# Token-major final normalisation for the first three output blocks of the last tile

A Trainium2 kernel in raw Bass, reviewed for correctness before it was run.

## The reference

~~~python
import jax, jax.numpy as jnp
from jax import lax
import numpy as np
D_MODEL = 1024
BATCH = 1
SEQ = 2048
DEPTH = 1
DEC_BATCH = 8
DEC_SEQ = 4
PAST_LEN = 16384
PAGE_SIZE = 128
W_A = D_MODEL // 2
HGRN_EXPAND = 128
H_A = W_A // HGRN_EXPAND
DK = HGRN_EXPAND
DV = W_A // H_A
CHUNK = 32
W_B = D_MODEL // 2
POOL_WINDOWS = (2, 4, 8, 16)
N_POOL_GROUPS = len(POOL_WINDOWS)
G_B = W_B // N_POOL_GROUPS
POOL_BUF = max(POOL_WINDOWS) - 1
D_IN = 4 * W_A + 2 * W_B + 2 * D_MODEL
EPS = 1e-6
kernel_name = 'hgrn2_pool_gated_hybrid_step'
def _rmsnorm(x, g):
    x32 = x.astype(jnp.float32)
    y = x32 * lax.rsqrt(jnp.mean(x32 * x32, axis=-1, keepdims=True) + EPS)
    return (y * g.astype(jnp.float32)).astype(x.dtype)
def _hgrn2_chunked(q, k, v, logf, s0):
    B, T, H, _ = q.shape
    C = CHUNK if T >= CHUNK else T
    n = -(-T // C)
    pad = n * C - T
    def to_chunks(a):
        a = jnp.pad(a, ((0, 0), (0, pad), (0, 0), (0, 0)))
        return a.reshape(B, n, C, H, a.shape[-1]).transpose(1, 0, 3, 2, 4)
    qc, kc, vc, gc = to_chunks(q), to_chunks(k), to_chunks(v), to_chunks(logf)
    causal = jnp.tril(jnp.ones((C, C), dtype=bool))
    def step(S, blk):
        qb, kb, vb, gb = blk
        b = jnp.cumsum(gb, axis=2)
        ref = b[:, :, C // 2:C // 2 + 1]
        b_last = b[:, :, C - 1:C]
        scores = jnp.einsum('bhtd,bhsd->bhts', qb * jnp.exp(b - ref), kb * jnp.exp(ref - b))
        scores = jnp.where(causal, scores, 0.0)
        o = (jnp.einsum('bhts,bhsv->bhtv', scores, vb)
             + jnp.einsum('bhtd,bhdv->bhtv', qb * jnp.exp(b), S))
        S = (jnp.exp(b_last[:, :, 0])[..., None] * S
             + jnp.einsum('bhsd,bhsv->bhdv', kb * jnp.exp(b_last - b), vb))
        return S, o
    S, o = lax.scan(step, s0, (qc, kc, vc, gc))
    o = o.transpose(1, 0, 3, 2, 4).reshape(B, n * C, H, -1)[:, :T]
    return o, S
def _multiscale_pool(u, buf, pos0):
    B, T, _ = u.shape
    u32 = u.astype(jnp.float32)
    ext = jnp.concatenate([buf.astype(jnp.float32), u32], axis=1)
    cs = jnp.concatenate([jnp.zeros((B, 1, W_B), jnp.float32), jnp.cumsum(ext, axis=1)], axis=1)
    pos = pos0 + jnp.arange(T)
    outs = []
    for gi, w in enumerate(POOL_WINDOWS):
        lo, hi = gi * G_B, (gi + 1) * G_B
        s = cs[:, POOL_BUF + 1:POOL_BUF + 1 + T, lo:hi] - cs[:, POOL_BUF + 1 - w:POOL_BUF + 1 - w + T, lo:hi]
        cnt = jnp.minimum(pos + 1, w).astype(jnp.float32)
        outs.append(s / cnt[None, :, None])
    return jnp.concatenate(outs, axis=-1) - u32
def _layer(x, s0, buf0, pos0, lb, norm_g, w_in, hgrn_norm_g, w_proj_a, w_pool, pool_scale, w_proj_b, w_out):
    B, T, _ = x.shape
    dt = x.dtype
    h = _rmsnorm(x, norm_g)
    z = h @ w_in
    q, f, i, g_a, u, g_b, m_a, m_b = jnp.split(
        z, np.cumsum([W_A, W_A, W_A, W_A, W_B, W_B, D_MODEL]).tolist(), axis=-1)
    fgate = lb + (1.0 - lb) * jax.nn.sigmoid(f.astype(jnp.float32))
    logf = jnp.log(fgate)
    kin = 1.0 - fgate
    qf = jax.nn.silu(q.astype(jnp.float32)) * (DK ** -0.5)
    hd = lambda a: a.reshape(B, T, H_A, -1)
    o, s_new = _hgrn2_chunked(hd(qf), hd(kin), hd(i.astype(jnp.float32)), hd(logf), s0)
    o = _rmsnorm(o, hgrn_norm_g) * jax.nn.silu(hd(g_a.astype(jnp.float32)))
    y_a = o.reshape(B, T, W_A).astype(dt) @ w_proj_a
    pooled = _multiscale_pool(u, buf0, pos0).reshape(B, T, N_POOL_GROUPS, G_B)
    mixed = jnp.einsum('btgc,gcd->btgd', pooled, w_pool.astype(jnp.float32)).reshape(B, T, W_B)
    yb = mixed * pool_scale.astype(jnp.float32) * jax.nn.silu(g_b.astype(jnp.float32))
    y_b = yb.astype(dt) @ w_proj_b
    merged = jax.nn.sigmoid(m_a) * y_a + jax.nn.sigmoid(m_b) * y_b
    out = x + merged @ w_out
    new_buf = jnp.concatenate([buf0.astype(dt), u], axis=1)[:, -POOL_BUF:]
    return out, s_new, new_buf
def setup_inputs(seed: int = 0) -> dict:
    key = jax.random.key(seed)
    ks = jax.random.split(key, 14)
    nrm = lambda k, s: jax.random.normal(k, s, jnp.float32)
    return {
        'x_prompt': nrm(ks[0], (BATCH, SEQ, D_MODEL)),
        'x_sample': nrm(ks[1], (DEC_BATCH, DEC_SEQ, D_MODEL)),
        'state_hgrn': 0.5 * nrm(ks[2], (DEPTH, DEC_BATCH, H_A, DK, DV)),
        'state_pool': nrm(ks[3], (DEPTH, DEC_BATCH, POOL_BUF, W_B)),
        'norm_g': 1.0 + 0.02 * nrm(ks[4], (DEPTH, D_MODEL)),
        'w_in': nrm(ks[5], (DEPTH, D_MODEL, D_IN)) * D_MODEL ** -0.5,
        'lb_logits': 0.1 * nrm(ks[6], (DEPTH + 1, W_A)),
        'hgrn_norm_g': 1.0 + 0.02 * nrm(ks[7], (DEPTH, DV)),
        'w_proj_a': nrm(ks[8], (DEPTH, W_A, D_MODEL)) * W_A ** -0.5,
        'w_pool': nrm(ks[9], (DEPTH, N_POOL_GROUPS, G_B, G_B)) * G_B ** -0.5,
        'pool_scale': 1.0 + 0.1 * nrm(ks[10], (DEPTH, W_B)),
        'w_proj_b': nrm(ks[11], (DEPTH, W_B, D_MODEL)) * W_B ** -0.5,
        'w_out': nrm(ks[12], (DEPTH, D_MODEL, D_MODEL)) * D_MODEL ** -0.5,
        'final_norm_g': 1.0 + 0.02 * nrm(ks[13], (D_MODEL,)),
    }
def reference(x_prompt, x_sample, state_hgrn, state_pool, norm_g, w_in, lb_logits, hgrn_norm_g,
              w_proj_a, w_pool, pool_scale, w_proj_b, w_out, final_norm_g):
    lbs = jnp.cumsum(jax.nn.softmax(lb_logits.astype(jnp.float32), axis=0), axis=0)
    yp, ys = x_prompt, x_sample
    hp, pp, hs, ps = [], [], [], []
    for l in range(DEPTH):
        s0p = jnp.zeros((BATCH, H_A, DK, DV), jnp.float32)
        b0p = jnp.zeros((BATCH, POOL_BUF, W_B), x_prompt.dtype)
        yp, s_p, b_p = _layer(yp, s0p, b0p, 0, lbs[l], norm_g[l], w_in[l], hgrn_norm_g[l],
                              w_proj_a[l], w_pool[l], pool_scale[l], w_proj_b[l], w_out[l])
        ys, s_s, b_s = _layer(ys, state_hgrn[l].astype(jnp.float32), state_pool[l], PAST_LEN, lbs[l],
                              norm_g[l], w_in[l], hgrn_norm_g[l], w_proj_a[l], w_pool[l],
                              pool_scale[l], w_proj_b[l], w_out[l])
        hp.append(s_p.astype(state_hgrn.dtype)); pp.append(b_p.astype(state_pool.dtype))
        hs.append(s_s.astype(state_hgrn.dtype)); ps.append(b_s.astype(state_pool.dtype))
    y_prompt = _rmsnorm(yp, final_norm_g)
    y_sample = _rmsnorm(ys, final_norm_g)
    return (y_prompt, y_sample, jnp.stack(hp), jnp.stack(pp), jnp.stack(hs), jnp.stack(ps))
_drawn_inputs = setup_inputs
def setup_inputs(seed=0):
    import zlib
    import numpy as np
    out = dict(_drawn_inputs(seed))
    spreads = {}
    factors = {}
    for name, (base, spread) in spreads.items():
        noise = np.random.default_rng([zlib.crc32(name.encode()), seed]).standard_normal(out[name].shape)
        drawn = base * np.exp(spread * noise) if base else spread * noise
        out[name] = __import__('jax').numpy.asarray(drawn.astype(out[name].dtype))
    for name, factor in factors.items():
        out[name] = (out[name] * factor).astype(out[name].dtype)
    return out
~~~

## The kernel before

This version passed the check below.

Parts that the change does not touch are left out, as marked.

~~~python
from contextlib import ExitStack
import numpy as np
import concourse.bass as bass
from concourse import mybir
F32 = mybir.dt.float32
F32R = mybir.dt.float32r
U32 = mybir.dt.uint32
ALU = mybir.AluOpType
ACT = mybir.ActivationFunctionType
P = 128
D = 1024
KD = D // P
SEQ = 2048
NB, NT = 8, 4
SAMPLE = NB * NT
T = 416
TILES = (SEQ + SAMPLE) // T
H = 4
G = 4
CHUNK = 32
NG = 3
PT = T - SAMPLE
BUF = 15
WINDOWS = (2, 4, 8, 16)
EPS = 1e-6
QSCALE = float(P) ** -0.5
RAW = 2
RING = 4
AHEAD = RING - 1
EARLY = 4
WARM = 4
FIRST = EARLY + 2
UNITS = [(kind, h) for h in range(H) for kind in "fqig"]
# ... lines 34 to 39 left out
NU = len(UNITS)
SLOT = {u: s for s, u in enumerate(UNITS)}
ACCS = []
for _kind, _i in UNITS:
    ACCS += [("ya", _i), ("yb", _i)] if _kind == "y" else [(_kind, _i)]
NA = len(ACCS)
ACC = {a: n for n, a in enumerate(ACCS)}
NZ = 4
LAST_ACC = [ACC[("yb", i)] if kind == "y" else ACC[(kind, i)] for kind, i in UNITS]
MIX_SLOT = {22: 0, 23: 1, 25: 2, 26: 3}
MEANS_SPLIT = {19 + 2 * g: g for g in range(G)}
XSQ_SLOT = {28 + 2 * k: k for k in range(KD)}
XNORM = 46
H_SLOT = {47 + k: k for k in range(KD)}
SCALED = [(kind, i) for kind, i in UNITS if kind in ("f", "q", "g", "b", "ma", "mb")]
# ... lines 55 to 64 left out
        B4_USES.append(("xssq", 0))
B5_USES.append(("yssq", 0))
C_NG, C_GN, C_PS, C_FG, C_LB = 0, 8, 9, 13, 21
C_N = 29
Y_ORDER = [k for _, k in sorted([(4 * h + 13, h) for h in range(H)]
                                + [(s + 0.5, 4 + g) for s, g in MIX_SLOT.items()])]
MASKS = 24
SMASKS = 10
ZEROED = 9
LN_EXP = "natural_log_exp_and_others"
LB_STEPS = 8
KJ = 4
DQ, DG, DR0, DR1, DK, C_FAC = 0, 4, 5, 8, 10, 14
LOWER, UPPER = slice(0, P // 2), slice(P // 2, P)
TAIL = [slice(0, T // 2), slice(T // 2, T)]
RC_FIRST = G + 1
YNORM = 4
SPLIT_SOONER = [4 * _h + 5 for _h in range(H)]
OUTPUT_SLOT = (5, 6, 7, 9)
def step_kernel(nc, xT, w_all, consts, w_pool, s_in, buf_in, yT, sp_out, pp_out, ss_out, ps_out):
    with ExitStack() as ctx:
        start = (int(nc.sbuf_base) + 63) // 64 * 64
        top = [start]
        def put(name, shape, dt=F32, at=None, parts=P):
            size = 4 * int(np.prod(shape))
            if at is None:
                at = top[0]
                top[0] += (size + 31) // 32 * 32
            return nc.alloc_sbuf_tensor_at(name, [parts, *shape], dt, offset=at)
        def region(size):
            at = top[0]
            top[0] += (size + 31) // 32 * 32
            return at
        B = 4 * T
        BS = (B + 255) // 256 * 256
# ... lines 100 to 108 left out
        pads = [h_at + k * BS + B for k in range(2 * KD)]
        def pad(name, shape):
            assert 4 * int(np.prod(shape)) <= BS - B
            return put(name, shape, F32, pads.pop())
# ... lines 113 to 138 left out
        gA = [put(f"gA{i}", [T], F32, r3 + a * B) for i, a in enumerate((0, 2, 4))]
        gB = [put(f"gB{i}", [T], F32, r3 + a * B) for i, a in enumerate((1, 3, 5))]
        mA = [put(f"mA{i}", [T], F32, r3 + (6 + i) * B) for i in range(2)]
        mB = [put(f"mB{i}", [T], F32, r3 + (8 + i) * B) for i in range(2)]
        s_all = put("s_all", [4, P], F32, r3)
        h0 = [put(f"h0_{k}", [T], F32, r3 + k * B) for k in range(KD)]
        bg_own = region(B)
        bg = [put("bg0", [T], F32, bg_own), put("bg1", [T], F32, r3 + 4 * B), put("bg2", [T], F32, r3 + 5 * B)]
        pa = put("pa", [BUF + T], F32, r3 + 6 * B)
        pb = put("pb", [BUF + T], F32, r3 + 6 * B + 1728)
        pooled = [put(f"pooled{i}", [T], F32, r3 + 6 * B + 3456 + i * B) for i in range(2)]
        h32 = [put(f"h32_{i}", [T], F32, r3 + (4 + i) * B) for i in range(2)]
        ysq = [put(f"ysq{i}", [T], F32, r3 + i * B) for i in range(2)]
        yacc = put("yacc", [T], F32, r3 + 6 * B)
        yrs = put("yrs", [T], F32, r3 + 8 * B)
        xsq_at = region(2 * B)
        xsq = [put(f"xsq{i}", [T], F32, xsq_at + i * B) for i in range(2)]
        xacc_at = region(B)
        xacc = put("xacc", [T], F32, xacc_at)
        sqh_at = region(B)
        sqh = put("sqh", [T], F32R, sqh_at)
        sql = {n: put(f"sql_{n}", [T], F32R, at) for n, at in (("head", hg[names.index("osq")]), ("y", r3 + 6 * B))}
        xrs = xsq[0]
        xr_at = region(KD * B)
        xres = put("xres", [KD, T], F32, xr_at)
        s0 = [put(f"s0_{i}", [NB, P], F32, at) for i, at in enumerate((r3 + 4 * 4 * P, y_at + (KD + 5) * BS))]
        snew = [put(f"snew{i}", [NB, P], F32, at) for i, at in enumerate((r3 + 4 * B, xr_at + 4 * NB * P))]
        ktm_at = region(4 * 4 * P)
        ktm = put("ktm", [4, P], F32, ktm_at)
        ks = put("ks", [P], F32R, ktm_at + 3 * 4 * P)
        so_at = [r3 + 7 * B, xr_at + 2 * 4 * NB * P]
# ... lines 170 to 191 left out
        EXT = BUF + T
# ... lines 193 to 216 left out
        Z = [ctx.enter_context(nc.psum_tensor(f"Z{i}", [P, 512], F32)) for i in range(NZ)]
        B4, B5, B6, B7 = [ctx.enter_context(nc.psum_tensor(f"B{i}", [P, 512], F32)) for i in range(4, 8)]
        k_mem = nc.dram_tensor("k_blocks", (T, P), F32, kind="Internal").ap()
        v_mem = nc.dram_tensor("v_blocks", (T, P), F32, kind="Internal").ap()
        def sem(name):
            return ctx.enter_context(nc.semaphore(name))
# ... lines 223 to 242 left out
        lb_made, zeroed, ptmp_made = sem("lb_made"), sem("zeroed"), sem("ptmp_made")
        wph_made, wplo_made, pmh_made, pml_made = sem("wph_made"), sem("wplo_made"), sem("pmh_made"), sem("pml_made")
        x0_summed, scaled, tail_read = sem("x0_summed"), sem("scaled"), sem("tail_read")
        kj_made, dq_made = sem("kj_made"), sem("dq_made")
        kt_made, k_kept, ktm_landed = sem("kt_made"), sem("k_kept"), sem("ktm_landed")
        v_scaled, v_kept, vtm_landed = sem("v_scaled"), sem("v_kept"), sem("vtm_landed")
        ssplit, xsplit, ysplit = sem("ssplit"), sem("xsplit"), sem("ysplit")
        halves_added, xfolded, yfolded = sem("halves_added"), sem("xfolded"), sem("yfolded")
        ssplit_hi, xsplit_hi, ysplit_hi = sem("ssplit_hi"), sem("xsplit_hi"), sem("ysplit_hi")
        k_made, win_made, merged = sem("k_made"), sem("win_made"), sem("merged")
        xacc_made, yacc_made, masks = sem("xacc_made"), sem("yacc_made"), sem("masks")
        smasks, so_done, so_made, kh_made, split_k, split_v = (sem("smasks"), sem("so_done"), sem("so_made"), sem("kh_made"),
                                                               sem("split_k"),
                                                      sem("split_v"))
        tail_made, tail_squared, tail_summed = sem("tail_made"), sem("tail_squared"), sem("tail_summed")
        z_read = [sem(f"z_read{i}") for i in range(NZ)]
        b4_read, b5_read = sem("b4_read"), sem("b5_read")
        def first(t):
            return t == 0
        def rows(g, j):
            r = 3 - j if g == 1 else j
            return slice(r * CHUNK, (r + 1) * CHUNK)
        def nth(t, per, i):
            return t * per + (i + 1)
        def acc_ready(t, kind, i):
            return nth(t, NA, ACC[(kind, i)])
        def z_bank(kind, i):
            return Z[ACC[(kind, i)] % NZ]
        def z_sem(kind, i):
            return z_read[ACC[(kind, i)] % NZ]
        def z_done(t, kind, i):
            return nth(t, NA // NZ, ACC[(kind, i)] // NZ)
        def b4_done(t, use, h):
            return nth(t, len(B4_USES), B4_USES.index((use, h))) + 1
        def b5_done(t, use, h):
# ... lines 278 to 300 left out
        def _(sp):
            for i in range(4):
                sp.dma_start(xin[:, 2 * i:2 * i + 2, :], xT[0, :, 2 * i:2 * i + 2, :]).then_inc(x0_landed[i], 16)
                if i == 0:
                    sp.dma_start(cst[:], consts).then_inc(cst_landed, 16)
                if i == 0:
                    sp.dma_start(wraw[0][:], w_all[0]).then_inc(w_landed[0], 16)
            sp.dma_start(wraw[1][:], w_all[1]).then_inc(w_landed[1], 16)
            for n in range(RAW, EARLY):
                sp.dma_start(wraw0[n - RAW][:], w_all[n]).then_inc(w0_landed[n - RAW], 16)
            sp.dma_start(wpl[:], w_pool).then_inc(wpl_landed, 16)
            for n in range(EARLY, FIRST):
                sp.wait_ge(wlo_made, n - EARLY + 1)
                sp.dma_start(wraw[n % RAW][:], w_all[n]).then_inc(w_landed[n % RAW], 16)
            def tile(t, last):
                for s in range(NU):
# ... lines 317 to 325 left out
                    if (n < NU or not last) and not (first(t) and n < FIRST):
                        sp.wait_ge(wlo_made, nth(t, NU, s))
                        sp.dma_start(wraw[n % RAW][:], w_all[n % NU]).then_inc(w_landed[n % RAW], 16)
                    if s == 29 and not last:
                        sp.wait_ge(ylo_made, nth(t, 8, 7))
                        sp.dma_start(xin[:], xT[t + 1]).then_inc(xin_landed, 16)
                    if s == 13 and not first(t):
                        y_store(t - 1)
                    if s == 6 and last:
                        sp.wait_ge(ysplit, t)
                        sp.dma_start(s0[0][:], s_in[0]).then_inc(s0_landed[0], 16)
                        sp.wait_ge(acc_done, t * NA)
                        sp.dma_start(s0[1][:], s_in[1]).then_inc(s0_landed[1], 16)
                        sp.wait_ge(h32_made, (TILES - 1) * KD)
                        sp.dma_start(exts[:, :, :, 0:BUF], buf_in).then_inc(buf_landed, 16)
                    if last and s in (13, 17, 21, 25):
                        h = (s - 13) // 4
                        sp.wait_ge(s_made, s_value(t, last, h, NG + NB - 1))
                        sp.dma_start(ss_out[h], snew[min(h, 1)][:]).then_inc(snew_stored, 16)
                        if h < 2:
                            sp.wait_ge(o_done, nth(t, H, h))
                            sp.dma_start(s0[h][:], s_in[h + 2]).then_inc(s0_landed[h], 16)
                    if s == 32:
                        if last:
                            sp.wait_ge(snew_stored, 16 * H)
                        else:
                            sp.wait_ge(y_stored, t * 16)
                        sp.dma_start(xres[:], xT[t]).then_inc(xres_landed, 16)
                if last:
                    sp.dma_start(sp_out, carry[:]).then_inc(ends_stored, 16)
                    sp.wait_ge(ybm_made, nth(t, G, G - 1))
                    sp.dma_start(pp_out, ext[:, :, PT:PT + BUF]).then_inc(ends_stored, 16)
                    sp.dma_start(ps_out, exts[:, :, :, NT:NT + BUF]).then_inc(ends_stored, 16)
                    parts = [(0, 2), (2, 4), (4, 6), (6, 7), (7, KD)]
                    for lo, hi in parts:
                        sp.wait_ge(y_made, t * KD + hi)
                        sp.dma_start(yT[t, :, lo:hi, :], xres[:, lo:hi, :]).then_inc(y_stored, 16)
                    sp.wait_ge(ends_stored, 48)
                    sp.wait_ge(snew_stored, 16 * H)
                    sp.wait_ge(y_stored, 16 * (TILES - 1 + len(parts)))
            def values_out(t, h):
                n = t * H + h
                sp.wait_ge(z_sem("i", h), z_done(t, "i", h))
                sp.wait_ge(vtm_landed, n * 32)
                for a in range(4):
                    sp.dma_start(v_mem[:, a * CHUNK:(a + 1) * CHUNK].rearrange("(c i) j -> i c j", i=CHUNK),
                                 vt[a * CHUNK:(a + 1) * CHUNK, :].rearrange("p (c j) -> p c j", j=CHUNK)
                                 ).then_inc(v_kept, 16)
            def keys_out(t, last, h):
                n = t * H + h
                rows_out = PT if last else T
                sp.wait_ge(kt_made, n + 1)
                if n:
                    sp.wait_ge(ktm_landed, k_value(t, last, h - 1) if h else 32 * n)
                for a in range(4):
                    sp.dma_start(k_mem[0:rows_out, a * CHUNK:(a + 1) * CHUNK].rearrange("(c i) j -> i c j", i=CHUNK),
                                 kt[a * CHUNK:(a + 1) * CHUNK, 0:rows_out].rearrange("p (c j) -> p c j", j=CHUNK)
                                 ).then_inc(k_kept, 16)
            def keys_in(t, last, h):
# ... lines 385 to 388 left out
                if not last:
                    sp.dma_start(ktm[0:SAMPLE, 3, :], k_mem[PT:T]).then_inc(ktm_landed, 16)
            def values_in(t, last, h):
                n = t * H + h
# ... lines 393 to 396 left out
                sp.dma_start(vtm[:, 0:NG, :], v_mem[0:PT].rearrange("(g p) v -> p g v", p=P)).then_inc(vtm_landed, 16)
                sp.dma_start(vtm[0:SAMPLE, 3, :], v_mem[PT:T]).then_inc(vtm_landed, 16)
            def y_store(t):
                sp.wait_ge(y_made, nth(t, KD, KD - 1))
                sp.dma_start(yT[t], xres[:]).then_inc(y_stored, 16)
            tile(0, False)
            for t in range(1, TILES - 1):
# ... lines 404 to 406 left out
        def _(pe):
            def three(out, parts, k_rhs, first, final):
                (wh, wl), (xh, xl) = parts, k_rhs
                pe.matmul(out, wh, xh, start=first, stop=False)
                pe.matmul(out, wh, xl, start=False, stop=False)
                return pe.matmul(out, wl, xh, start=False, stop=final)
            def small(t, last, s):
                for h in range(H):
                    base = 4 * h
                    if s == base + 12:
# ... lines 417 to 420 left out
                        else:
                            pe.matmul(B5[:, 0:T], ones_r[:], sqh[:], start=True, stop=True).then_inc(ssq_done, 1)
                    if s == base + (7 if last else 8):
                        pe.wait_ge(kj_made, nth(t, KJ * H, KJ * h + KJ - 1))
# ... lines 425 to 448 left out
                    if s == base + 8:
# ... lines 450 to 453 left out
                        elif last:
                            pe.wait_ge(s_made, s_value(t, last, h - 1, NG + NB - 1))
                        else:
                            pe.wait_ge(s_made, s_value(t, last, h - 1, 3))
# ... lines 458 to 461 left out
                        if not last:
                            mm = pe.matmul(B6[:, 3 * P:4 * P], ktm[:, 3, :], vtm[:, 3, :], start=True, stop=True)
                        mm.then_inc(p_done, 1)
                        if last:
                            pe.wait_ge(vms_made, 2 * h + 1)
# ... lines 467 to 473 left out
                if s in MIX_SLOT:
# ... lines 475 to 481 left out
                    elif g == 1:
                        pe.wait_ge(s_made, s_value(t, last, H - 1, NG + NB - 1 if last else 3))
                    else:
                        pe.wait_ge(ybm_made, nth(t, G, g - 2))
                    three((B7, B6)[g % 2][:, 0:T], (wph[:, g, :], wplo[:, g, :]),
                          (pooled_hi[g % 2][:], pooled_lo[g % 2][:]), True, True).then_inc(mix_done, 1)
                if s == XNORM and not last:
                    pe.wait_ge(b4_read, b4_done(t, "xssq", 0) - 1)
                    pe.wait_ge(xsplit, t + 1)
                    pe.matmul(B4[:, 0:T], ones_r[:], sqh[:], start=True, stop=True).then_inc(xssq_done, 1)
                if s == YNORM and not first(t):
                    y_squares(t - 1, False)
            def sample_products(h, bank, v):
                pe.wait_ge(split_k, h + 1)
                pe.matmul(bank[:], ks[0:3 * SAMPLE], v[0:3 * SAMPLE], start=True, stop=True).then_inc(p_done, 1)
            def sample_states(t, h):
                pe.wait_ge(s0_landed[h % 2], 16 * (h // 2 + 1))
                if not h:
                    pe.wait_ge(ybm_made, t * G)
                else:
                    pe.wait_ge(s_made, s_value(t, True, h - 1, NG + NB - 1))
                for b in range(NB):
                    r, j = divmod(b, 4)
                    mm = pe.matmul(B6[j * CHUNK:(j + 1) * CHUNK, r * P:(r + 1) * P], q2[h % 2][:, PT:T],
                                   s0[h % 2][:, b, :], start=True, stop=True)
                mm.then_inc(so_done, 1)
            def y_squares(t, last):
                pe.wait_ge(ysplit, t + 1)
                pe.wait_ge(b5_read, b5_done(t, "yssq", 0) - 1)
                if not last:
                    pe.matmul(B5[:, 0:T], ones_r[:], sqh[:], start=True, stop=True).then_inc(yssq_done, 1)
                else:
                    pe.wait_ge(ybm_made, nth(t, G, G - 1))
                    for bank, c in zip((B5, B6), TAIL):
                        pe.matmul(bank[:, c], ones_r[:], sqh[:, c], start=True, stop=False)
                        pe.matmul(bank[:, c], ones_r[:], sql["y"][:, c], start=False, stop=False)
                    for i, (bank, c) in enumerate(zip((B5, B6), TAIL)):
                        pe.wait_ge(tail_squared, i + 1)
                        pe.matmul(bank[:, c], ones_r[:].bitcast(F32), ysq[(KD - 1) % 2][:, c], start=False,
                                  stop=True).then_inc(tail_summed, 1)
            def sum_squares(bank, what, final=True):
                pe.matmul(bank[:, 0:T], ones_r[:], sqh[:], start=True, stop=False)
                return pe.matmul(bank[:, 0:T], ones_r[:], sql[what][:], start=False, stop=final)
            def outputs(t, last, h):
                pe.wait_ge(b4_read, b4_done(t, "scores", h))
                pe.wait_ge(b5_read, b5_done(t, "o", h) - 1)
                for g in range(3):
                    c = slice(g * P, (g + 1) * P)
                    pe.matmul(B5[:, c], vtm[:, g, :], at_sb[:, c], start=(g == 0), stop=False,
                              skip_group_check=True)
                a3 = ats[:] if last else at_sb[:, PT:T]
                pe.matmul(B5[:, PT:T], vtm[:, 3, :], a3, start=False, stop=False,
                          skip_group_check=True)
                pe.wait_ge(s_made, s_value(t, last, h, NG - 1))
                pe.wait_ge(s0_copied, nth(t, H, h))
                pe.wait_ge(q_made, nth(t, 3 * H, 3 * h + 2))
# ... lines 538 to 544 left out
                if last:
                    pe.wait_ge(smasks, SMASKS)
                    for r in range(2):
                        mm = pe.matmul(B5[:, PT:T], so[h // 2][:, r, :], sel[r][:].rearrange("p b n -> p (b n)"),
                                       start=False, stop=(r == 1), skip_group_check=True)
                mm.then_inc(o_done, 1)
            def product(t, s, acc, blocks):
                opened(t, acc)
                out = Z[ACC[acc] % NZ][:, 0:T]
                for i, (k, hi, lo, ready, value) in enumerate(blocks):
                    if ready is not None:
                        pe.wait_ge(ready, value)
                    mm = part(s, out, k, hi, lo, i == 0, i == len(blocks) - 1)
                mm.then_inc(acc_done, 1)
            def opened(t, acc):
                n = ACC[acc]
                pe.wait_ge(z_read[n % NZ], t * (NA // NZ) + n // NZ)
            def part(s, out, k, hi, lo, first, final):
                c = slice(k * P, (k + 1) * P)
                return three(out, (whi[s % RING][:, c], wlo[s % RING][:, c]), (hi[:], lo[:]), first, final)
# ... lines 565 to 644 left out
        def _(act):
# ... lines 646 to 693 left out
            def tile(t, last):
                for s in range(NU):
# ... lines 696 to 733 left out
                    for h in range(H):
                        if s == 4 * h + 9:
                            act.wait_ge(t1_made, t * H + h)
                            if not (first(t) or last):
                                act.activation(rst[LOWER], B5[UPPER, 0:T], ACT.Square).then_inc(osq_made, 1)
                            act.activation(o_sb[:], B5[:, 0:T], ACT.Copy).then_inc(b5_read, 1)
                    for g in range(G):
                        if s == 17 + 2 * g and not first(t):
# ... lines 742 to 744 left out
                            if last:
                                act.activation(ext[:, g, BUF:BUF + PT], z[:, 0:PT], ACT.Copy)
                                act.activation(exts[:, g, :, BUF:BUF + NT],
                                               z[:, PT:T].rearrange("p (b n) -> p b n", n=NT),
                                               ACT.Copy).then_inc(z_sem("u", g), 1)
                            else:
                                act.activation(ext[:, g, BUF:EXT], z[:, 0:T], ACT.Copy).then_inc(z_sem("u", g), 1)
                        if s == 18 + 2 * g:
                            if g == 3:
                                act.wait_ge(ylo_made, nth(t, 8, Y_ORDER.index(4)))
                            sigmoid(t, "b", g, bg[g % 3], sb_made)
                    if s == 20:
                        if first(t):
                            act.wait_ge(wpl_landed, 16)
                        act.wait_ge(sc_done, nth(t, H, H - 1))
                        act.activation(wph[:], wpl[:], ACT.Copy).then_inc(wph_made, 1)
                    if s in MEANS_SPLIT:
                        g = MEANS_SPLIT[s]
# ... lines 763 to 765 left out
                        if g >= 2:
                            act.wait_ge(mix_done, nth(t, G, g - 2))
                        act.activation(pooled_hi[g % 2][:], pooled[g % 2][:], ACT.Copy).then_inc(pmh_made, 1)
                    for h in range(H):
                        if s == 4 * h + 13:
                            act.wait_ge(og_made, nth(t, H, h))
                            act.activation(yhi[h][:], og[h % 2][:], ACT.Copy).then_inc(yhi_made, 1)
                    if s in MIX_SLOT:
                        g = MIX_SLOT[s]
                        act.wait_ge(ybm_made, nth(t, G, g))
                        act.activation(yhi[4 + g][:], bg[g % 3][:], ACT.Copy).then_inc(yhi_made, 1)
                    kind, j = UNITS[s - 1] if s else (None, 0)
                    if kind == "ma":
                        sigmoid(t, "ma", j, gA[j % 3], z_sem("ma", j))
                    if kind == "mb":
                        sigmoid(t, "mb", j, gB[j % 3], z_sem("mb", j))
                    if s in XSQ_SLOT and not last:
                        x_square(t, XSQ_SLOT[s])
                    if s == XNORM and not last:
                        act.preload_act_table_set(LN_EXP)
                        x_norm(t + 2, xrs)
                        x_norm_exp(t + 2, b4_done(t, "xssq", 0), xrs)
                    if kind == "y":
                        act.wait_ge(merged, nth(t, KD, j))
                        act.activation(mhi[j][:], mA[j % 2][:], ACT.Copy).then_inc(mhi_made, 1)
                    if s in H_SLOT and not last:
                        h_hi(t + 2, H_SLOT[s])
                    if kind == "out":
                        y_square(t, j)
                if last:
                    act.preload_act_table_set(LN_EXP)
                    for i, c in enumerate(TAIL):
                        act.wait_ge(tail_made, i + 1)
                        if i == 0:
                            act.wait_ge(yacc_made, nth(t, KD - 1, KD - 4))
                        act.activation(ysq[(KD - 1) % 2][:, c], xres[:, KD - 1, c], ACT.Square).then_inc(tail_squared, 1)
                    for i, (bank, c) in enumerate(zip((B5, B6), TAIL)):
                        act.wait_ge(tail_summed, i + 1)
                        act.activation(yrs[:, c], bank[:, c], ACT.Ln, bias=eps_t[:], scale=1.0 / D).then_inc(tail_read, 1)
                    for i, c in enumerate(TAIL):
                        act.wait_ge(tail_read, i + 1)
                        ins = act.activation(yrs[:, c], yrs[:, c], ACT.Exp, scale=-0.5)
                    ins.then_inc(yrs_made, 1)
            def y_norm(t):
                act.wait_ge(yssq_done, t + 1)
                act.activation(yrs[:], B5[:, 0:T], ACT.Ln, bias=eps_t[:], scale=1.0 / D).then_inc(b5_read, 1)
                act.wait_ge(b5_read, b5_done(t, "yssq", 0))
                act.activation(yrs[:], yrs[:], ACT.Exp, scale=-0.5).then_inc(yrs_made, 1)
            def y_square(t, j):
                act.wait_ge(z_sem("out", j), z_done(t, "out", j))
                if j >= 3:
                    act.wait_ge(yacc_made, nth(t, KD - 1, j - 3))
                act.activation(yacc[:] if j == 0 else ysq[j % 2][:], xres[:, j, :], ACT.Square).then_inc(ysq_made, 1)
            act.preload_act_table_set(LN_EXP)
            act.wait_ge(zeroed, ZEROED)
            act.wait_ge(cst_landed, 16)
            def weighted_hi(k):
                act.wait_ge(x0_landed[k // 2], 16)
                act.activation(hhi[k][:], xin[:, k, :], ACT.Copy,
                               scale=cst[:, C_NG + k:C_NG + k + 1]).then_inc(hhi_made, 1)
            def square(k):
                act.activation(h0[k][:], xin[:, k, :], ACT.Square).then_inc(xsq_made, 1)
# ... lines 828 to 840 left out
            act.wait_ge(lb_made, 3)
            act.activation(lb[:, 3:5], lb[:, 3:5], ACT.Exp).then_inc(lbe_made, 1)
            for n in range(3, FIRST):
                if n >= RING:
# ... lines 845 to 854 left out
        def _(dve):
# ... lines 856 to 859 left out
            def values(t, h):
# ... lines 861 to 865 left out
                dve.transpose(v[:, 1, ::-1], zv[:, 1])
                dve.transpose(vt[:, PT:T], z[:, PT:T]).then_inc(z_sem("i", h), 1)
            def h_block(value, k):
                if k == 0:
# ... lines 870 to 1030 left out
            def tile(t, last):
                for s in range(NU):
# ... lines 1033 to 1089 left out
                    for h in range(H):
# ... lines 1091 to 1108 left out
                        if s == 4 * h + 7:
                            if last:
                                dve.wait_ge(kh_made, h + 1)
                                low_rows(ks, B7[0:SAMPLE, 3 * P:4 * P], 2).then_inc(split_k, 1)
                        if s == 4 * h + 3 and not first(t):
                            values(t, h)
                        if s == 4 * h + 7:
                            if last:
                                dve.wait_ge(vtm_landed, 32 * nth(t, H, h))
                                v = vs[h // 2]
                                dve.wait_ge(split_v, 2 * h + 1)
                                low_rows(v, vtm[0:SAMPLE, 3, :], 1).then_inc(split_v, 1)
                                dve.wait_ge(split_v, 2 * h + 2)
                                dve.wait_ge(smasks, SMASKS)
# ... lines 1123 to 1160 left out
                        residual(t, j)
                    if s in H_SLOT and not last:
                        h_block(t + 2, H_SLOT[s])
                        if H_SLOT[s] == KD - 1:
                            h_block(t + 2, KD)
                    if s == 27 and not last:
                        for g in range(G):
                            ins = dve.memset(rc[:, g, :], 1.0 / WINDOWS[g])
                        ins.then_inc(rc_used, 1)
                if last:
                    y_split(t, True)
                    dve.wait_ge(acc_done, acc_ready(t, "out", KD - 1))
                    for c in TAIL:
                        dve.tensor_tensor(xres[:, KD - 1, c], z_bank("out", KD - 1)[:, c], xres[:, KD - 1, c],
                                          ALU.add).then_inc(tail_made, 1)
                    output(t, range(KD))
            def y_split(t, last):
                dve.wait_ge(yacc_made, nth(t, KD - 1, KD - 3 if last else KD - 2))
                if last:
                    dve.wait_ge(ssq_done, nth(t, H, H - 1))
                else:
                    dve.wait_ge(xssq_done, t + 2)
                if last:
                    split_squares(yacc, "y", (ysplit_hi, ysplit), t + 1)
                else:
                    fold_squares(yacc, ysq[0], (ysplit_hi, ysplit), t + 1, yfolded)
            def stack_squares(src, made, value):
                dve.tensor_copy(sqh[LOWER], src[LOWER]).then_inc(made[0], 1)
                dve.wait_ge(made[0], value)
                dve.tensor_tensor(sqh[UPPER], src[LOWER], sqh[LOWER].bitcast(F32), ALU.subtract).then_inc(made[1], 1)
            def fold_squares(src, other, made, value, folded):
                dve.tensor_copy(other[LOWER], src[UPPER]).then_inc(folded, 1)
                dve.wait_ge(folded, 2 * value - 1)
                dve.tensor_tensor(src[LOWER], src[LOWER], other[LOWER], ALU.add).then_inc(folded, 1)
                dve.wait_ge(folded, 2 * value)
                stack_squares(src, made, value)
            def split_squares(src, what, made, value):
                dve.tensor_copy(sqh[:], src[:]).then_inc(made[0], 1)
                dve.wait_ge(made[0], value)
                dve.tensor_tensor(sql[what][:], src[:], sqh[:].bitcast(F32), ALU.subtract).then_inc(made[1], 1)
            def output(t, blocks):
                dve.wait_ge(yrs_made, t + 1)
                for j in blocks:
                    dve.scalar_tensor_tensor(out=xres[:, j, :], in0=xres[:, j, :],
                                             scalar=cst[:, C_FG + j:C_FG + j + 1], in1=yrs[:], op0=ALU.mult,
                                             op1=ALU.mult).then_inc(y_made, 1)
            zero = [ext[:, :, 0:BUF], carry[:], at_sb[:], ats[:], fac[:], ktm[:, 3, :], vtm[:, 3, :]]
            for z in zero:
                dve.memset(z, 0.0).then_inc(zeroed, 1)
            dve.memset(eps_t[:], EPS).then_inc(zeroed, 1)
            dve.wait_ge(masks, 1)
            dve.tensor_copy(ones_r[:], ones[:]).then_inc(zeroed, 1)
            l0, l1 = cst[:, C_LB:C_LB + H], cst[:, C_LB + H:C_LB + 2 * H]
            dve.wait_ge(cst_landed, 16)
# ... lines 1215 to 1218 left out
            def weighted_lo(k):
                dve.wait_ge(hhi_made, k + 1)
                dve.scalar_tensor_tensor(out=hlo[k][:], in0=xin[:, k, :], scalar=cst[:, C_NG + k:C_NG + k + 1],
                                         in1=hhi[k][:].bitcast(F32), op0=ALU.mult,
                                         op1=ALU.subtract).then_inc(hlo_made, 1)
            def scale(kind, i):
                if kind in ("y", "out"):
                    return
# ... lines 1227 to 1232 left out
                elif kind == "u":
                    dve.tensor_tensor(ext[:, i, BUF:EXT], z, xrs0[:], ALU.mult).then_inc(z_sem(kind, i), 1)
                else:
                    dve.tensor_tensor(z, z, xrs0[:], ALU.mult).then_inc(scaled, 1)
            def bounds():
                dve.wait_ge(lbe_made, 1)
                dve.tensor_tensor(lb[:, 6], lb[:, 3], lb[:, 4], ALU.add).then_inc(lb_made, 1)
                dve.wait_ge(lb_made, 4)
                dve.reciprocal(lb[:, 7], lb[:, 6]).then_inc(lb_made, 1)
# ... lines 1242 to 1387 left out
def kernel(x_prompt, x_sample, state_hgrn, state_pool, norm_g, w_in, lb_logits, hgrn_norm_g, w_proj_a, w_pool,
# ... lines 1389 to 1399 left out
    blocks = []
    for kind, i in UNITS:
        if kind == "y":
            blocks.append(np.concatenate([column_block(wa, i * P), column_block(wb, i * P)], axis=1))
        elif kind == "out":
            blocks.append(column_block(wo, i * P))
        else:
            blocks.append(column_block(win, first[kind] + i * P))
    consts = np.concatenate([ng.reshape(KD, P).T, hn.reshape(1, P).T, psc.reshape(G, P).T, fg.reshape(KD, P).T,
                             lbl.reshape(2, H, P).transpose(2, 0, 1).reshape(P, 2 * H)], axis=1)
    arrays = {
        "xT": x, "w_all": np.stack(blocks), "consts": consts, "w_pool": wp[0].transpose(1, 0, 2),
        "s_in": sh[0].transpose(1, 2, 0, 3), "buf_in": spl[0].reshape(NB, BUF, G, P).transpose(3, 2, 0, 1),
    }
    arrays = {n: np.ascontiguousarray(v) for n, v in arrays.items()}
    outs = {"yT": x.shape, "sp_out": (P, H, P), "pp_out": (P, G, BUF), "ss_out": (H, P, NB, P),
            "ps_out": (P, G, NB, BUF)}
    nc = bacc.Bacc("TRN2", target_bir_lowering=False, num_devices=1)
    args = [nc.dram_tensor(n, v.shape, mybir.dt.from_np(v.dtype), kind="ExternalInput").ap()
            for n, v in arrays.items()]
    args += [nc.dram_tensor(n, v, F32, kind="ExternalOutput").ap() for n, v in outs.items()]
    step_kernel(nc, *args)
    r = run_bass_kernel_spmd(nc, [arrays], core_ids=[0]).results[0]
    y = np.asarray(r["yT"]).transpose(0, 3, 2, 1).reshape(SEQ + SAMPLE, D)
    return (
        np.ascontiguousarray(y[:SEQ]).reshape(1, SEQ, D),
        np.ascontiguousarray(y[SEQ:]).reshape(NB, NT, D),
        np.ascontiguousarray(np.asarray(r["sp_out"]).transpose(1, 0, 2)).reshape(1, 1, H, P, P),
        np.ascontiguousarray(np.asarray(r["pp_out"]).transpose(2, 1, 0)).reshape(1, 1, BUF, G * P),
        np.ascontiguousarray(np.asarray(r["ss_out"]).transpose(2, 0, 1, 3)).reshape(1, NB, H, P, P),
        np.ascontiguousarray(np.asarray(r["ps_out"]).transpose(2, 3, 1, 0)).reshape(1, NB, BUF, G * P),
    )
~~~

## The change

The tail of the last tile is shortened by splitting the final RMSNorm between engines. Blocks 0 to 2 of `xres` are weighted by the final gain on ScalarE and transposed on the PE so that tokens lie on partitions. They are then scaled by a per-token reciprocal root, `yrc`, and stored through a new output `yt_out`. VectorE keeps only blocks 3 to 7, and the host puts the two parts together.

~~~diff
--- before.py
+++ after.py
@@ -76,13 +76,17 @@
 KJ = 4
 DQ, DG, DR0, DR1, DK, C_FAC = 0, 4, 5, 8, 10, 14
 LOWER, UPPER = slice(0, P // 2), slice(P // 2, P)
 TAIL = [slice(0, T // 2), slice(T // 2, T)]
+TB = 3
+TC = 4
+TR = T // TC
+TOKENS = [slice(c * TR, (c + 1) * TR) for c in range(TC)]
 RC_FIRST = G + 1
 YNORM = 4
 SPLIT_SOONER = [4 * _h + 5 for _h in range(H)]
 OUTPUT_SLOT = (5, 6, 7, 9)
-def step_kernel(nc, xT, w_all, consts, w_pool, s_in, buf_in, yT, sp_out, pp_out, ss_out, ps_out):
+def step_kernel(nc, xT, w_all, consts, w_pool, s_in, buf_in, yT, yt_out, sp_out, pp_out, ss_out, ps_out):
     with ExitStack() as ctx:
         start = (int(nc.sbuf_base) + 63) // 64 * 64
         top = [start]
         def put(name, shape, dt=F32, at=None, parts=P):
@@ -150,8 +154,12 @@
         h32 = [put(f"h32_{i}", [T], F32, r3 + (4 + i) * B) for i in range(2)]
         ysq = [put(f"ysq{i}", [T], F32, r3 + i * B) for i in range(2)]
         yacc = put("yacc", [T], F32, r3 + 6 * B)
         yrs = put("yrs", [T], F32, r3 + 8 * B)
+        yt = put("yt", [TC, TB * P], F32, y_at)
+        assert 4 * TC * TB * P <= 4 * BS
+        yrc = put("yrc", [TC], F32, y_at + 4 * BS)
+        yall = put("yall", [T], F32, y_at + 5 * BS)
         xsq_at = region(2 * B)
         xsq = [put(f"xsq{i}", [T], F32, xsq_at + i * B) for i in range(2)]
         xacc_at = region(B)
         xacc = put("xacc", [T], F32, xacc_at)
@@ -254,8 +262,10 @@
         smasks, so_done, so_made, kh_made, split_k, split_v = (sem("smasks"), sem("so_done"), sem("so_made"), sem("kh_made"),
                                                                sem("split_k"),
                                                       sem("split_v"))
         tail_made, tail_squared, tail_summed = sem("tail_made"), sem("tail_squared"), sem("tail_summed")
+        weighted, turned, yall_made, tokens_summed = sem("weighted"), sem("turned"), sem("yall_made"), sem("tokens_summed")
+        yrc_made, yt_made, yt_stored = sem("yrc_made"), sem("yt_made"), sem("yt_stored")
         z_read = [sem(f"z_read{i}") for i in range(NZ)]
         b4_read, b5_read = sem("b4_read"), sem("b5_read")
         def first(t):
             return t == 0
@@ -355,15 +365,16 @@
                     sp.dma_start(sp_out, carry[:]).then_inc(ends_stored, 16)
                     sp.wait_ge(ybm_made, nth(t, G, G - 1))
                     sp.dma_start(pp_out, ext[:, :, PT:PT + BUF]).then_inc(ends_stored, 16)
                     sp.dma_start(ps_out, exts[:, :, :, NT:NT + BUF]).then_inc(ends_stored, 16)
-                    parts = [(0, 2), (2, 4), (4, 6), (6, 7), (7, KD)]
+                    parts = [(3, 5), (5, 6), (6, 7), (7, KD)]
                     for lo, hi in parts:
-                        sp.wait_ge(y_made, t * KD + hi)
+                        sp.wait_ge(y_made, t * KD + hi - TB)
                         sp.dma_start(yT[t, :, lo:hi, :], xres[:, lo:hi, :]).then_inc(y_stored, 16)
                     sp.wait_ge(ends_stored, 48)
                     sp.wait_ge(snew_stored, 16 * H)
                     sp.wait_ge(y_stored, 16 * (TILES - 1 + len(parts)))
+                    sp.wait_ge(yt_stored, 32)
             def values_out(t, h):
                 n = t * H + h
                 sp.wait_ge(z_sem("i", h), z_done(t, "i", h))
                 sp.wait_ge(vtm_landed, n * 32)
@@ -514,12 +525,35 @@
                     pe.wait_ge(ybm_made, nth(t, G, G - 1))
                     for bank, c in zip((B5, B6), TAIL):
                         pe.matmul(bank[:, c], ones_r[:], sqh[:, c], start=True, stop=False)
                         pe.matmul(bank[:, c], ones_r[:], sql["y"][:, c], start=False, stop=False)
+                    pe.wait_ge(weighted, TB)
+                    pe.wait_ge(b4_read, b4_done(t, "scores", H - 1))
+                    turn(t, 0, range(TB))
+                    turn(t, 1, range(1))
                     for i, (bank, c) in enumerate(zip((B5, B6), TAIL)):
                         pe.wait_ge(tail_squared, i + 1)
                         pe.matmul(bank[:, c], ones_r[:].bitcast(F32), ysq[(KD - 1) % 2][:, c], start=False,
                                   stop=True).then_inc(tail_summed, 1)
+                    pe.wait_ge(z_sem("out", 6), z_done(t, "out", 6))
+                    for c in range(TC):
+                        if c % 2 == 0:
+                            pe.wait_ge(yall_made, c // 2 + 1)
+                        mm = pe.matmul(z_bank("out", 6)[0:TR, 2 * c:2 * c + 2], yall[:, TOKENS[c]], ones_r[:, 0:2].bitcast(F32),
+                                       start=True, stop=True)
+                    mm.then_inc(tokens_summed, 1)
+                    turn(t, 1, range(1, TB))
+                    for c in range(2, TC):
+                        turn(t, c, range(TB))
+            def turn_bank(c):
+                return (B4, B7, z_bank("out", 4), z_bank("out", 5))[c]
+            def turn(t, c, blocks):
+                if c >= 2:
+                    pe.wait_ge(z_sem("out", c + 2), z_done(t, "out", c + 2))
+                for j in blocks:
+                    mm = pe.transpose(turn_bank(c)[0:TR, j * P:(j + 1) * P], xres[:, j, TOKENS[c]], ident[:])
+                if j == TB - 1:
+                    mm.then_inc(turned, 1)
             def sum_squares(bank, what, final=True):
                 pe.matmul(bank[:, 0:T], ones_r[:], sqh[:], start=True, stop=False)
                 return pe.matmul(bank[:, 0:T], ones_r[:], sql[what][:], start=False, stop=final)
             def outputs(t, last, h):
@@ -791,8 +825,12 @@
                     if s in H_SLOT and not last:
                         h_hi(t + 2, H_SLOT[s])
                     if kind == "out":
                         y_square(t, j)
+                    if kind == "out" and last and j < TB:
+                        act.wait_ge(ysq_made, nth(t, KD, j))
+                        act.activation(xres[:, j, :], xres[:, j, :], ACT.Copy,
+                                       scale=cst[:, C_FG + j:C_FG + j + 1]).then_inc(weighted, 1)
                 if last:
                     act.preload_act_table_set(LN_EXP)
                     for i, c in enumerate(TAIL):
                         act.wait_ge(tail_made, i + 1)
@@ -805,8 +843,21 @@
                     for i, c in enumerate(TAIL):
                         act.wait_ge(tail_read, i + 1)
                         ins = act.activation(yrs[:, c], yrs[:, c], ACT.Exp, scale=-0.5)
                     ins.then_inc(yrs_made, 1)
+                    act.wait_ge(tokens_summed, 1)
+                    act.activation(yrc[0:TR], z_bank("out", 6)[0:TR, 0:2 * TC:2], ACT.Ln, bias=eps_t[0:TR],
+                                   scale=1.0 / D).then_inc(yrc_made, 1)
+                    act.wait_ge(yrc_made, 1)
+                    act.activation(yrc[0:TR], yrc[0:TR], ACT.Exp, scale=-0.5).then_inc(yrc_made, 1)
+                    act.wait_ge(yrc_made, 2)
+                    for c, bank in enumerate((B4, B7, z_bank("out", 4), z_bank("out", 5))):
+                        act.wait_ge(turned, c + 1)
+                        act.activation(yt[0:TR, c, :], bank[0:TR, 0:TB * P], ACT.Copy,
+                                       scale=yrc[0:TR, c:c + 1]).then_inc(yt_made, 1)
+                        if c % 2:
+                            act.wait_ge(yt_made, c + 1)
+                            act.dma_start(yt_out[:, c - 1:c + 1, :], yt[0:TR, c - 1:c + 1, :]).then_inc(yt_stored, 16)
             def y_norm(t):
                 act.wait_ge(yssq_done, t + 1)
                 act.activation(yrs[:], B5[:, 0:T], ACT.Ln, bias=eps_t[:], scale=1.0 / D).then_inc(b5_read, 1)
                 act.wait_ge(b5_read, b5_done(t, "yssq", 0))
@@ -1172,9 +1223,12 @@
                     dve.wait_ge(acc_done, acc_ready(t, "out", KD - 1))
                     for c in TAIL:
                         dve.tensor_tensor(xres[:, KD - 1, c], z_bank("out", KD - 1)[:, c], xres[:, KD - 1, c],
                                           ALU.add).then_inc(tail_made, 1)
-                    output(t, range(KD))
+                    for i, c in enumerate(TAIL):
+                        dve.wait_ge(tail_squared, i + 1)
+                        dve.tensor_tensor(yall[:, c], yacc[:, c], ysq[(KD - 1) % 2][:, c], ALU.add).then_inc(yall_made, 1)
+                    output(t, range(TB, KD))
             def y_split(t, last):
                 dve.wait_ge(yacc_made, nth(t, KD - 1, KD - 3 if last else KD - 2))
                 if last:
                     dve.wait_ge(ssq_done, nth(t, H, H - 1))
@@ -1411,17 +1465,18 @@
         "xT": x, "w_all": np.stack(blocks), "consts": consts, "w_pool": wp[0].transpose(1, 0, 2),
         "s_in": sh[0].transpose(1, 2, 0, 3), "buf_in": spl[0].reshape(NB, BUF, G, P).transpose(3, 2, 0, 1),
     }
     arrays = {n: np.ascontiguousarray(v) for n, v in arrays.items()}
-    outs = {"yT": x.shape, "sp_out": (P, H, P), "pp_out": (P, G, BUF), "ss_out": (H, P, NB, P),
+    outs = {"yT": x.shape, "yt_out": (TR, TC, TB * P), "sp_out": (P, H, P), "pp_out": (P, G, BUF), "ss_out": (H, P, NB, P),
             "ps_out": (P, G, NB, BUF)}
     nc = bacc.Bacc("TRN2", target_bir_lowering=False, num_devices=1)
     args = [nc.dram_tensor(n, v.shape, mybir.dt.from_np(v.dtype), kind="ExternalInput").ap()
             for n, v in arrays.items()]
     args += [nc.dram_tensor(n, v, F32, kind="ExternalOutput").ap() for n, v in outs.items()]
     step_kernel(nc, *args)
     r = run_bass_kernel_spmd(nc, [arrays], core_ids=[0]).results[0]
-    y = np.asarray(r["yT"]).transpose(0, 3, 2, 1).reshape(SEQ + SAMPLE, D)
+    y = np.asarray(r["yT"]).transpose(0, 3, 2, 1).reshape(SEQ + SAMPLE, D).copy()
+    y[-T:, 0:TB * P] = np.asarray(r["yt_out"]).transpose(1, 0, 2).reshape(T, TB * P)
     return (
         np.ascontiguousarray(y[:SEQ]).reshape(1, SEQ, D),
         np.ascontiguousarray(y[SEQ:]).reshape(NB, NT, D),
         np.ascontiguousarray(np.asarray(r["sp_out"]).transpose(1, 0, 2)).reshape(1, 1, H, P, P),
~~~

## The check

The check is the build for the chip, then a run in the instruction-level simulator with its race detector on. The run must end, and the outputs must be finite and agree with the reference within bounds. The ways it can end:

A. it passes
B. a data race: two accesses to the same memory (SBUF, PSUM or DRAM) that nothing orders, a PSUM bank conflict among them
C. a semaphore race: a wait that different increments can meet, or an increment or clear that is not ordered with a wait and can change what the wait sees
D. deadlock or hang: instructions wait on each other for ever, whether the build finds the cycle, the simulator stops, or the run times out
E. NaN or inf turns up in an output or on the way
F. wrong values: finite, but they differ from the reference by more than the check allows
G. a read of memory that was never written or still holds another tile's data, or an access out of bounds
H. the build refuses the kernel: no space, an operand or instruction that the hardware rules do not allow, or a check of the builder such as low-precision accumulation
I. the chip stops the program with an error

## The review, before the run

Some code is hidden, including the definition of `ident` and most of the layout, so those points are inferred from use. Only tile t = 4 changes; T = 416, TC = 4, TR = 104.

**Sum of squares for `yrc` (least trusted).** `yall` is made by `dve.tensor_tensor(yall[:, c], yacc[:, c], ysq[(KD - 1) % 2][:, c], ALU.add)`. It should hold blocks 0 to 6 plus block 7.
- `yacc` is placed by `put("yacc", [T], F32, r3 + 6 * B)`. The split's low half is placed by `("y", r3 + 6 * B)` in `sql`. These are the same bytes.
- `y_split(t, True)` comes earlier in the DVE stream and calls `split_squares(yacc, "y", ...)`. That copies `yacc` into `sqh` and then writes `sql["y"] = yacc - sqh`, in place over `yacc`.
- The old tail was safe, because after the split only the PE read the two halves `sqh` and `sql["y"]`.
- The new add therefore reads the rounding remainder of blocks 0 to 6, not their sum. `yall` is about the squares of block 7 alone.
- The mean falls to about one eighth, so `yrc` is about sqrt(8) = 2.8 times too large. So are all 416 tokens by 384 features that the host writes into `y[-T:, 0:TB * P]`.
- This covers all of `y_sample` and the last 384 prompt rows in those columns. Blocks 3 to 7 stay right, since `yrs` uses both halves plus block 7.
- The value stays finite. The remainder is tiny beside 128 squares, so Ln sees a positive number.

**Is that read a race?** The in-place subtract precedes the `tail_made` instructions on DVE. ACT waits `tail_made` before it raises `tail_squared`, and DVE waits `tail_squared`. The read is ordered after the overwrite. The PE only reads `sql["y"]`.

**`xres` blocks 0 to 2.** `y_square` waits on `z_sem("out", j)`, the square raises `ysq_made`, and the in-place weighting waits `nth(t, KD, j)`. `weighted` reaches 3 and the PE waits for `TB`. `output` no longer touches these blocks. Safe.

**PSUM.**
- With the Z banks cycling by four, out 4, 5, 6 and 7 lie in Z0, Z1, Z2 and Z3. Turns 2 and 3 wait for the readers of out 4 and 5, and the token sums wait for out 6.
- B4 waits for the last scores read. B7's final mix is covered by the wait on `ybm_made` for G-1.
- The four start=True sums share Z2 in disjoint columns. As the Trainium skill's PSUM page says, start clears written-bits and not data, and nothing there accumulates further.
- ACT reads each bank only after `turned` or `tokens_summed`, while the PE writes others. No collision found.

**Counts.**
- `turned` rises only at j = 2, in the order c = 0, 1, 2, 3, matching `c + 1`.
- `yall_made` reaches 2, waited as 1 and 2. `yrc_made` reaches 2.
- `yt_stored` reaches 32, waited once in full.
- `y_made` gains 5 in this tile, and the waits at `t * KD + hi - TB` ask for 2, 3, 4 and 5. `len(parts)` is 4 in the final wait. Each new semaphore has one producing engine or queue.

**Deadlock.** DVE makes the tail and ACT squares it. DVE then makes `yall`, the PE sums the tokens, and ACT makes `yrc`. `yrs_made` does not depend on the token sums. No cycle.

**Memory reuse.** `yt` takes 6144 of 7168 bytes at `y_at`; `yrc` and `yall` sit in slots 4 and 5. The PE's earlier reads there end before `acc_done` for out 7 (for `yall`) and `tokens_summed` (for `yrc` and `yt`). ACT's own writes are covered by `tail_squared`.

**Shapes and host.** The transpose output is 104 by 128, and three fit in 384 of 512 columns. The fp32 matmul gives 104 by 2, and columns 0, 2, 4 and 6 are read. `transpose(1, 0, 2)` restores token order. The unwritten `yT` blocks are overwritten on the host copy.

Chances: A 3%, B 4%, C 1%, D 1%, E 2%, F 85%, G 2%, H 2%, I 0%.

Forecast: F

## The result

The version read memory that it had not written, or went out of bounds.

~~~text
RuntimeError: Attempt to read data for sbuf tensor yacc_165 (id: 122) accessed memory that's potentially conflicting with
  - sql_y_175 (line 97, 
~~~

## The repair

A later version passed the same check. Against the failing version:

~~~diff
--- before.py
+++ after.py
@@ -159,19 +159,19 @@
         assert 4 * TC * TB * P <= 4 * BS
         yrc = put("yrc", [TC], F32, y_at + 4 * BS)
         yall = put("yall", [T], F32, y_at + 5 * BS)
         xsq_at = region(2 * B)
         xsq = [put(f"xsq{i}", [T], F32, xsq_at + i * B) for i in range(2)]
         xacc_at = region(B)
         xacc = put("xacc", [T], F32, xacc_at)
         sqh_at = region(B)
         sqh = put("sqh", [T], F32R, sqh_at)
-        sql = {n: put(f"sql_{n}", [T], F32R, at) for n, at in (("head", hg[names.index("osq")]), ("y", r3 + 6 * B))}
+        sql = {n: put(f"sql_{n}", [T], F32R, at) for n, at in (("head", hg[names.index("osq")]), ("y", y_at + 6 * BS))}
         xrs = xsq[0]
         xr_at = region(KD * B)
         xres = put("xres", [KD, T], F32, xr_at)
         s0 = [put(f"s0_{i}", [NB, P], F32, at) for i, at in enumerate((r3 + 4 * 4 * P, y_at + (KD + 5) * BS))]
         snew = [put(f"snew{i}", [NB, P], F32, at) for i, at in enumerate((r3 + 4 * B, xr_at + 4 * NB * P))]
         ktm_at = region(4 * 4 * P)
         ktm = put("ktm", [4, P], F32, ktm_at)
         ks = put("ks", [P], F32R, ktm_at + 3 * 4 * P)
         so_at = [r3 + 7 * B, xr_at + 2 * 4 * NB * P]
~~~

## Why

**The fault.** Two SBUF tensors are placed on the same bytes. `yacc = put("yacc", [T], F32, r3 + 6 * B)` is one, and the entry `("y", r3 + 6 * B)` in the dictionary `sql` is the other. Both hold 416 four-byte words.

In the last tile these steps come in this order; steps 2 and 4 and the additions of step 3 are VectorE's:

1. The accumulations leave the sum of the squares of blocks 0 to 6 in `yacc`. The split needs the last of them: `yacc_made` must reach `nth(t, KD - 1, KD - 3 if last else KD - 2)`, which is 7t + 6. That means six additions onto the square of block 0.
2. `y_split(t, True)` calls `split_squares(yacc, "y", (ysplit_hi, ysplit), t + 1)`. It copies `yacc` into `sqh`. It then subtracts `sqh` from `yacc` and writes the remainder to `sql["y"]`, in place over `yacc`.
3. The two `tail_made` additions on `xres` follow, and ScalarE squares block 7 into `ysq`.
4. The new line `dve.tensor_tensor(yall[:, c], yacc[:, c], ysq[(KD - 1) % 2][:, c], ALU.add)` reads `yacc`.

At step 4 the bytes were last written under the name `sql_y`. The simulator refuses this VectorE read, since the bytes now belong to another tensor. The message names this pair: a read for `yacc_165`, in conflict with `sql_y_175`.

Among the printed lines, `sql["y"]` is written only in the last tile, and the new add is the only read of `yacc` after that write.

Sharing alone did not fail before the change. `pa` and `mA[0]` also start at `r3 + 6 * B`, and the earlier kernel passed. There, the printed code's last read of `yacc` was the subtract itself. After it, the PE read that sum through `sqh` and `sql["y"]`.

Ordering is not the fault. The subtract precedes the `tail_made` instructions on VectorE. ScalarE waits for `tail_made`, and the add waits for `tail_squared`. The read always comes after the overwrite.

**The values.** Had the read been allowed, `yall` would have held the remainder of blocks 0 to 6 plus the square of block 7. Its sum over features would be about one eighth of the intended one, so `yrc` would be about 2.8 times too large. This is worked out from the code and not run.

**The repair.** One line changes: the entry for `"y"` moves to `y_at + 6 * BS`. The subtract now writes elsewhere, and `yacc` keeps the full sum for the add.

This is a cure, since the add now gets the operand it needs. The sums that feed `yrs` still receive `sqh`, `sql["y"]` and the square of block 7, so blocks 3 to 7 are unaffected.

The new place does not meet the other new buffers. `yt` fills part of the first four slots at `y_at`, `yrc` is in slot 4 and `yall` in slot 5. The rest of the change, such as the transposes, the PSUM banks, the stores and the host copy, is the same in the passing version and has no part in the fault.

**Not settled.** The message is cut off after `(line 97, ` and does not name the reading instruction or list any further conflicts. What else lies in slot 6 at `y_at` is in lines left out. That reusing it is safe rests on the passing run.

## On a chip

By the code it would do harm on a chip: the add would read the split's remainder in place of the sum, and the first three blocks of the last tile's output would come out about 2.8 times too large, finite and without an error. This rests on the code alone and was not run; the simulator stopped at the read.

## The review in hindsight

The review named the cause and chose another letter. It found that `yacc` and `sql["y"]` "are the same bytes", that the split writes "in place over `yacc`", and that the new add reads the remainder. It also closed the race correctly, through `tail_made` and `tail_squared`.

By the code, "The value stays finite" is right. The step that went wrong is going from there to F at 85% with G left at 2%. It assumed that the run would carry the remainder as far as the output comparison. It did not ask whether the simulator would let the read through.

Two separate `put` calls give these bytes two names. The last writer before the add is `sql["y"]`, while the reader uses the name `yacc`. Outcome G covers a read of memory that still holds another tile's data, so that pairing pointed before any run to a refused read, ahead of any comparison of values.

The other closed points agree with the passing version, which keeps those lines unchanged.

## What to carry to other kernels

When a change adds a later read of an existing buffer, list every tensor placed on the same bytes and find the last write before the new read, in-place writes under another name included. Overlaid tensors were accepted here as long as each was read before the next name took over the bytes; one late read through the old name broke that. If the stale bytes belong to another SBUF tensor, expect this simulator to refuse a VectorE read such as this add before any output is compared.
